# A change to a kernel

A Trainium2 kernel in raw Bass. Each change is traced through the code before it is run; then its result is given, and at the end why.

## The inputs

From the reference program:

~~~python
D_MODEL = 1024
BATCH = 1
SEQ = 2048
DEPTH = 1
HEAD_DIM = 64
N_HEADS_A = 8
N_HEADS_B = 8
WIDTH_A = N_HEADS_A * HEAD_DIM
WIDTH_B = N_HEADS_B * HEAD_DIM
MIX_WIDTH = WIDTH_A + WIDTH_B
IN_SIZES = (WIDTH_A, WIDTH_A, WIDTH_A, WIDTH_B, WIDTH_B, WIDTH_B, MIX_WIDTH)
IN_COLS = sum(IN_SIZES)
DILATED_CONFIGS = ((128, 1), (512, 4), (2048, 16))
BLK = 128
N_BUCKETS = 32
MAX_DISTANCE = 2048
LN_EPS = 1e-5
DEEPNORM_ALPHA = (2.0 * DEPTH) ** 0.25
DEEPNORM_BETA = (8.0 * DEPTH) ** -0.25
kernel_name = "hybrid_dilated_stickbreaking_deepnorm"
_drawn_inputs = setup_inputs
def setup_inputs(seed: int = 0) -> dict:
    key = jax.random.key(seed)
    ks = jax.random.split(key, 10)
    x = jax.random.normal(ks[0], (BATCH, SEQ, D_MODEL), jnp.float32)
    ln0_g = 1.0 + 0.02 * jax.random.normal(ks[1], (D_MODEL,), jnp.float32)
    ln0_b = 0.02 * jax.random.normal(ks[2], (D_MODEL,), jnp.float32)
    col_scale = np.ones((IN_COLS,), np.float32)
    offs = np.concatenate([[0], np.cumsum(IN_SIZES)])
    col_scale[offs[2]:offs[3]] = DEEPNORM_BETA
    col_scale[offs[5]:offs[6]] = DEEPNORM_BETA
    w_in = (jax.random.normal(ks[3], (DEPTH, D_MODEL, IN_COLS), jnp.float32)
            * (D_MODEL ** -0.5) * jnp.asarray(col_scale))
    w_out = (jax.random.normal(ks[4], (DEPTH, MIX_WIDTH, D_MODEL), jnp.float32)
             * (MIX_WIDTH ** -0.5) * DEEPNORM_BETA)
    b_out = 0.02 * jax.random.normal(ks[5], (DEPTH, D_MODEL), jnp.float32)
    ln_g = 1.0 + 0.02 * jax.random.normal(ks[6], (DEPTH, D_MODEL), jnp.float32)
    ln_b = 0.02 * jax.random.normal(ks[7], (DEPTH, D_MODEL), jnp.float32)
    rel_bias = 0.5 * jax.random.normal(ks[8], (N_BUCKETS, N_HEADS_A), jnp.float32)
    return {"x": x, "ln0_g": ln0_g, "ln0_b": ln0_b, "w_in": w_in, "w_out": w_out,
            "b_out": b_out, "ln_g": ln_g, "ln_b": ln_b, "rel_bias": rel_bias}
def setup_inputs(seed=0):
    import zlib
    import numpy as np
    out = dict(_drawn_inputs(seed))
    spreads = {}
    factors = {'ln0_b': 2.73, 'b_out': 3.228, 'ln_g': 2.74, 'ln_b': 2.868, 'rel_bias': 8.0}
    for name, (base, spread) in spreads.items():
        noise = np.random.default_rng([zlib.crc32(name.encode()), seed]).standard_normal(out[name].shape)
        drawn = base * np.exp(spread * noise) if base else spread * noise
        out[name] = __import__('jax').numpy.asarray(drawn.astype(out[name].dtype))
    for name, factor in factors.items():
        out[name] = (out[name] * factor).astype(out[name].dtype)
    return out
~~~

## The kernel

This version passes the check below. Parts that the changes do not touch are left out, as marked.

~~~python
from contextlib import ExitStack
import numpy as np
import concourse.bass as bass
from concourse import mybir
F32 = mybir.dt.float32
F32R = mybir.dt.float32r
ALU = mybir.AluOpType
ACT = mybir.ActivationFunctionType
T = 2048
D = 1024
DH = 64
HEADS = 8
WIDTH = HEADS * DH
IN_COLS = 6 * WIDTH + 2 * WIDTH
GATE_COL = 6 * WIDTH
P = 128
KD = D // P
TB = T // P
CH = 512
NCH = T // CH
QB = CH // P
# ... lines 22 to 25 left out
TOE = 3 * P
# ... lines 27 to 57 left out
def block_selector():
    sel = np.zeros((QB, CH), np.float32)
# ... lines 60 to 67 left out
class Memory:
    def __init__(self, nc, stack):
        self.nc, self.stack = nc, stack
        self.semaphores = []
    def sb(self, name, shape, dtype=F32):
        return self.stack.enter_context(self.nc.sbuf_tensor(name, shape, dtype))
    def ps(self, name, shape=(P, CH)):
        return self.stack.enter_context(self.nc.psum_tensor(name, list(shape), F32))
    def ring(self, name, n, shape, dtype=F32):
        return [self.sb(f"{name}{i}", shape, dtype) for i in range(n)]
    def banks(self, name, n):
        return [self.ps(f"{name}{i}") for i in range(n)]
    def sems(self, name, n):
        return [self.sem(f"{name}{i}") for i in range(n)]
    def sem(self, name):
        self.semaphores.append(self.stack.enter_context(self.nc.semaphore(name)))
        return self.semaphores[-1]
SEGMENTS = (("qk", 3 * WIDTH, 2 * WIDTH, 8), ("vb", 5 * WIDTH, 0, 4), ("va", 2 * WIDTH, 0, 4),
            ("gate", GATE_COL + WIDTH, WIDTH, 4), ("qk", 0, 0, 8), ("gate", GATE_COL, 0, 4))
# ... lines 87 to 94 stand in the diff
    GROUPS = [(t, ch) for ch in range(NCH) for t in range(LEAD)]
    GROUPS += [(t, ch) for t in range(LEAD, W_TILES) for ch in range(NCH)]
# ... lines 97 to 102 stand in the diff
        if kind in ("vb", "va"):
            V_INDEX[n] = len(V_INDEX)
    V_GROUPS = list(V_INDEX)
    STORES = {"qk": 2, "gate": 1, "vb": 1, "va": 6}
    VB_FIRST = next(n for n, kind in enumerate(KIND) if kind == "vb")
    VB_LAST = max(n for n, kind in enumerate(KIND) if kind == "vb")
    def stored_by(n):
        return 16 * sum(STORES[KIND[i]] for i in range(n % ST_SLOTS, n + 1, ST_SLOTS))
    def of_kind(n, kinds):
        return sum(k in kinds for k in KIND[:n + 1])
    with ExitStack() as stack:
# ... lines 114 to 123 left out
        st = m.ring("st", ST_SLOTS, [P, 2 * CH])
# ... lines 125 to 127 left out
        vend_t = m.sb("vend_t", [2 * TB, CH])
# ... lines 129 to 132 left out
        x_loaded = m.sems("x_loaded", X_SLOTS)
        col_loaded, toe_loaded = m.sem("col_loaded"), m.sem("toe_loaded")
        ident_step, rb_set = m.sem("ident_step"), m.sem("rb_set")
        stats_done, mv_done, var_done, rstd_done = (m.sem("stats_done"), m.sem("mv_done"), m.sem("var_done"),
# ... lines 137 to 144 stand in the diff
        wa_hi_done, wa_split, h_stored = m.sem("wa_hi_done"), m.sem("wa_split"), m.sem("h_stored")
        w_loaded, w_hi_done, w_split = m.sem("w_loaded"), m.sem("w_hi_done"), m.sem("w_split")
        proj_done = m.sem("proj_done")
        first_done, second_done = m.sem("first_done"), m.sem("second_done")
        vt_done, tin_done, vtp_done = m.sem("vt_done"), m.sem("tin_done"), m.sem("vtp_done")
        vend_hi, vend_done, vend_tp, vend_copied = (m.sem("vend_hi"), m.sem("vend_done"), m.sem("vend_tp"),
# ... lines 151 to 157 stand in the diff
            return x_sb[2 * (a % A_SLOTS) + part][:].rearrange("p (k c) -> p k c", k=KD)
        def raw_of(t):
# ... lines 160 to 165 stand in the diff
                if n >= X_SLOTS:
                    sp.wait_ge(tp_done, KD * ((n - X_SLOTS) // QB + 1))
                sp.dma_start(x_sb[n % X_SLOTS][:], x[n * P:(n + 1) * P, :]) \
                    .then_inc(x_loaded[n % X_SLOTS], 16)
            def load_w(t):
                if t >= LEAD:
                    sp.wait_ge(w_split, t)
                done = w_first_loaded[t] if t < LEAD else w_loaded
                sp.dma_start(raw_of(t), w_tiles[t]).then_inc(done, 16)
            def load_wa(a):
                if a == 0:
                    sp.wait_ge(toe_stored, 16 * 12)
                if a >= A_SLOTS:
                    sp.wait_ge(wa_stored[a % A_SLOTS], 32 * (a // A_SLOTS))
                sp.dma_start(wa_slot(a, 0), w_tiles[W_TILES + a]).then_inc(wa_loaded[a % A_SLOTS], 16)
            def store_wa(a):
                sp.wait_ge(wa_split, a + 1)
                for part in range(2):
                    sp.dma_start(wa_d[a, part], wa_slot(a, 1 - part)).then_inc(wa_stored[a % A_SLOTS], 16)
            def store_h(i):
# ... lines 186 to 213 stand in the diff
                load_w(t)
            load_x(4)
            load_x(5)
            sp.wait_ge(w_split, 2)
            load_x(6)
            sp.wait_ge(w_split, 3)
            load_x(7)
            load_w(LEAD)
            for g in range(1, NCH):
                if g + 1 < NCH:
# ... lines 224 to 233 stand in the diff
                    sp.dma_start(rb[0:N_BUCKETS, :], rel_bias).then_inc(toe_loaded, 16)
                    sp.wait_ge(tp_done, STEPS)
                    for c in range(3):
                        sp.dma_start(x_sb[c][0:N_BUCKETS + 1, 0:TOE], onehot[:, c * TOE:(c + 1) * TOE]) \
                            .then_inc(toe_loaded, 16)
# ... lines 239 to 245 stand in the diff
                    if n == place - 4:
                        load_wa(a)
                    if n == place + 1:
                        store_wa(a)
                if n == VB_LAST + 3:
                    sp.wait_ge(vend_copied, 1)
                    for a in range(2):
# ... lines 253 to 265 stand in the diff
            pool.wait_ge(rb_set, 1)
            pool.memset(rb[:], MASKED).then_inc(rb_set, 1)
            pool.memset(ident[:], 0.0).then_inc(ident_step, 1)
            pool.wait_ge(ident_step, 1)
            pool.affine_select(out=ident[:], in_=ident[:], compare_op=ALU.not_equal, fill=1.0,
                               base=0, pattern=[[-1, P]], channel_multiplier=1) \
                .then_inc(ident_step, 1)
            for n in range(TB):
# ... lines 274 to 279 left out
            pool.wait_ge(toe_out, 3)
            for c in range(3):
                pool.dma_start(toe_row_d[c], x_sb[3 + c][0:HEADS, 0:TOE]).then_inc(toe_sent, 16)
            pool.wait_ge(toe_sent, 16 * 3)
            PAIRED = [(c, h) for c in range(3) for h in range(0, HEADS, 2)]
            for first_of in range(0, len(PAIRED), X_SLOTS):
                some = PAIRED[first_of:first_of + X_SLOTS]
                for i, (c, h) in enumerate(some):
                    pool.dma_start(x_sb[i][:, 0:2 * TOE], toe_row_d[c, h:h + 2, :].rearrange("h u -> (h u)")
                                   .partition_broadcast(P)).then_inc(toe_spread, 16)
                pool.wait_ge(toe_spread, 16 * (first_of + len(some)))
                for i, (c, h) in enumerate(some):
                    pool.dma_start(toe_d[c, h:h + 2, :, :].rearrange("h p u -> p h u"),
                                   x_sb[i][:, 0:2 * TOE].rearrange("p (h u) -> p h u", h=2)).then_inc(toe_stored, 16)
                pool.wait_ge(toe_stored, 16 * (first_of + len(some)))
        @block.tensor
        def _(pe):
# ... lines 297 to 313 left out
            def wait_acc(n):
# ... lines 315 to 318 left out
                else:
                    pe.wait_ge(second_done, n + 1)
            def transpose_values(n):
                v = V_INDEX[n]
                pe.wait_ge(tin_done, v + 1)
                if v == 0:
                    pe.wait_ge(toe_out, 3)
                if v >= V_SLOTS:
                    pe.wait_ge(second_done, V_GROUPS[v - V_SLOTS] + 1)
# ... lines 328 to 368 left out
        def _(act):
# ... lines 370 to 387 left out
            def first(n):
                kind = KIND[n]
                if n >= ST_SLOTS:
                    act.wait_ge(st_stored[n % ST_SLOTS], stored_by(n - ST_SLOTS))
                if kind in ("vb", "va"):
                    v = V_INDEX[n]
                    act.wait_ge(vtp_done, v + 1)
                    dst = st[n % ST_SLOTS][:].bitcast(F32R).rearrange("p (q x) -> p q x", x=2 * DH)
                    src = vtp[v % V_SLOTS][:].rearrange("p (q d) -> p q d", d=DH)
# ... lines 397 to 399 left out
                hi = st[n % ST_SLOTS][:, 0:CH]
# ... lines 401 to 449 left out
        def _(dve):
# ... lines 451 to 471 left out
            def second(n):
                kind = KIND[n]
                dve.wait_ge(first_done, n + 1)
                if kind in ("vb", "va"):
                    v = V_INDEX[n]
                    dst = st[n % ST_SLOTS][:].rearrange("p (q x) -> p q x", x=2 * DH)
                    src = vtp[v % V_SLOTS][:].rearrange("p (q d) -> p q d", d=DH)
# ... lines 479 to 481 left out
                hi, lo = st[n % ST_SLOTS][:, 0:CH], st[n % ST_SLOTS][:, CH:2 * CH]
# ... lines 483 to 486 left out
                last.then_inc(second_done, 1)
# ... lines 488 to 535 left out
            for n in range(MAIN, len(GROUPS)):
# ... lines 537 to 543 left out
                if n not in V_INDEX:
                    second(n)
                if n in A_AT:
                    a = A_AT.index(n)
# ... lines 548 to 554 stand in the diff
    def __init__(self, nc, stack, h_hi, h_lo):
        m = Memory(nc, stack)
        hi, lo = h_hi[:].rearrange("p k c -> p (k c)"), h_lo[:].rearrange("p k c -> p (k c)")
        self.k_both, self.q_hi2, self.q_lo0 = [hi[:, 0:T]], [hi[:, T:2 * T]], [lo[:, 0:T]]
        self.bias = [lo[:, T + 6 * P * i:T + 6 * P * (i + 1)].bitcast(F32).rearrange("p (c u) -> p c u", c=3)
                     for i in range(2)]
        self.qk_loaded, self.bias_loaded = m.sems("a_qk_loaded", 2), m.sems("bias_loaded", 2)
        self.first_loaded, self.zeros_set = m.sem("a_first_loaded"), m.sem("a_q_zeros_set")
    def add_others(self, nc, stack, tail):
        m = Memory(nc, stack)
        for tiles, name in ((self.k_both, "k_both"), (self.q_hi2, "q_hi2"), (self.q_lo0, "q_lo0")):
            tiles.append(m.sb(name, [P, T], F32R)[:])
        self.k_res = {1: m.sb("k_res4", [P, T], F32R)}
        self.q_hi_res = {1: m.sb("q_hi_res4", [P, T], F32R), 2: tail.q_hi_res16}
        self.q_lo_res = {1: m.sb("q_lo_res4", [P, T], F32R), 2: tail.q_lo_res16}
    def set_zeros(self, pool, q_lo):
        pool.memset(q_lo[DH:P, :].bitcast(F32), 0.0).then_inc(self.zeros_set, 1)
    def order(self, pool, c, par, done):
        pairs = [(self.q_hi_res[c][:], self.q_hi2[par]), (self.q_lo_res[c][:], self.q_lo0[par])]
        if c == 1:
            pairs.append((self.k_res[c][:], self.k_both[par]))
        for dst, src in pairs:
            last = pool.tensor_copy(dst.rearrange("p (r m) -> p r m", r=DILATIONS[c]),
                                    src.bitcast(F32).rearrange("p (m r) -> p r m", r=DILATIONS[c]))
        last.then_inc(done, 1)
    def load_qk(self, sp, qk_hi_d, qk_lo_d, head, par, loaded, cols=slice(0, T)):
        q, k = head * DH, head * DH + WIDTH
        for tile, half, src, row in ((self.k_both, 0, qk_hi_d, k), (self.k_both, DH, qk_lo_d, k),
                                     (self.q_hi2, 0, qk_hi_d, q), (self.q_hi2, DH, qk_hi_d, q),
                                     (self.q_lo0, 0, qk_lo_d, q)):
            sp.dma_start(tile[par][half:half + DH, cols].bitcast(F32), src[bass.ds(row, DH), cols]) \
                .then_inc(loaded, 16)
    def load_bias(self, sp, toe_d, head, par):
        for c in range(3):
# ... lines 589 to 595 stand in the diff
    STEPS = len(UNITS) * QB
    GROUPS = HEADS * NCH
    LAST = [QB * n + QB - 1 for n, (h, g, c) in enumerate(UNITS) if c == 0]
    TRANSPOSE_LAG, HIGH_LAG, LOW_LAG, VALUES_LAG = 8, 8, 8, 11
    W_SLOTS, W_IN, Z_SLOTS, T_SLOTS, PART_SLOTS, Q_SLOTS = 12, 4, 2, 2, 4, 3
    Q_ROW, K_ROW = 2 * WIDTH, 3 * WIDTH
    A_GROUPS = A_TILES * NCH
    A_STEPS = A_GROUPS * KD * 3
    FIRST = KD * 3
# ... lines 605 to 611 left out
    def deal():
# ... lines 613 to 621 left out
        done, out = 0.227 * FIRST, []
# ... lines 623 to 629 left out
    FIRST_FREE = next(n for n in range(GROUPS) if LAST[n] > A_END[A_TILES * (NCH - 1) - 1])
    def a_group(a):
        kind, row, _ = TILES[W_TILES + a % A_TILES]
        return kind, row, a // A_TILES
    A_STORES = [2 if a_group(a)[0] == "qk" else 1 for a in range(A_GROUPS)]
    def a_stored_by(a):
# ... lines 636 to 654 stand in the diff
        zeros = m.sb("zeros", [P, CH])
        ones_above = m.sb("ones_above", [P, CH])
        z_ps, t_ps, o_ps = m.banks("z_ps", Z_SLOTS), m.banks("wt_ps", T_SLOTS), m.banks("o_ps", 2)
        acc = m.banks("proj_a", 2)
        k_loaded = [m.sems(f"kb{par}_loaded", NCH) for par in range(2)]
        dv_loaded = [m.sems(f"dv{par}_loaded", NCH) for par in range(2)]
        q_loaded, gate_loaded = m.sems("qb_loaded", Q_SLOTS), m.sems("b_gate_loaded", 2)
        v_end_loaded = m.sems("v_end_loaded", 2)
        sel_loaded, mask_loaded, sel_done = m.sem("sel_loaded"), m.sem("mask_loaded"), m.sem("sel_done")
        zeros_set, q_zeros_set = m.sem("b_zeros_set"), m.sem("b_q_zeros_set")
        wa_loaded, h_loaded = m.sems("wa_loaded", 2), m.sems("h_loaded", 2)
        a_done, a_first, a_second = m.sem("a_done"), m.sem("a_first"), m.sem("a_second")
        z_done, w_done, scan_done = m.sem("z_done"), m.sem("w_done"), m.sem("scan_done")
# ... lines 668 to 674 stand in the diff
                if h >= 2:
                    sp.wait_ge(z_done, QB_STEPS * (h - 1))
                cols = slice(c * CH, (c + 1) * CH)
                row = K_ROW + h * DH
                sp.dma_start(k_both[h % 2][0:DH, cols].bitcast(F32), qk_hi_d[row:row + DH, cols]) \
                    .then_inc(k_loaded[h % 2][c], 16)
                sp.dma_start(k_both[h % 2][DH:P, cols].bitcast(F32), qk_lo_d[row:row + DH, cols]) \
                    .then_inc(k_loaded[h % 2][c], 16)
            def load_q(n):
                if n >= Q_SLOTS:
                    sp.wait_ge(z_done, LAST[n - Q_SLOTS] + 1)
                h, g = divmod(n, NCH)
                row, cols = Q_ROW + h * DH, slice(g * CH, (g + 1) * CH)
                for dst, src in ((q_hi2[n % Q_SLOTS][0:DH, :], qk_hi_d), (q_hi2[n % Q_SLOTS][DH:P, :], qk_hi_d),
                                 (q_lo0[n % Q_SLOTS][0:DH, :], qk_lo_d)):
                    sp.dma_start(dst.bitcast(F32), src[row:row + DH, cols]).then_inc(q_loaded[n % Q_SLOTS], 16)
# ... lines 691 to 708 left out
            def store_y(n):
                h, g = divmod(n, NCH)
                sp.wait_ge(y_done, n + 1)
                sp.dma_start(y_d[WIDTH + h * DH:WIDTH + (h + 1) * DH, g * CH:(g + 1) * CH], y_sum[n % 2][:]) \
                    .then_inc(y_stored[n % 2], 16)
            def load_wa(a):
                if a >= 2:
                    sp.wait_ge(a_done, a - 1)
                for part, tile in enumerate((wa_hi, wa_lo)):
                    sp.dma_start(tile[a % 2][:].bitcast(F32), wa_d[a % A_TILES, part]).then_inc(wa_loaded[a % 2], 16)
            def load_h(ch, piece):
                sp.wait_ge(a_done, A_TILES * (ch - 1))
# ... lines 721 to 723 left out
                sp.dma_start(tile[:, ks, :].bitcast(F32), h_d[ch - 2, part, :, ks, :]).then_inc(h_loaded[ch % 2], 16)
            def store_a(a):
                kind, row, ch = a_group(a)
                cols = slice(ch * CH, (ch + 1) * CH)
                sp.wait_ge(a_second, a + 1)
                hi, lo = st[a % 2][:, 0:CH], st[a % 2][:, CH:2 * CH]
                if kind == "qk":
                    sp.dma_start(qk_hi_d[row:row + P, cols], hi).then_inc(a_stored[a % 2], 16)
                    sp.dma_start(qk_lo_d[row:row + P, cols], lo).then_inc(a_stored[a % 2], 16)
                else:
                    sp.dma_start(gate_d[row:row + P, cols], lo).then_inc(a_stored[a % 2], 16)
            def load_first(upto):
                cols = slice(0, T - CH) if upto < NCH else slice(T - CH, T)
                stored = A_TILES * (upto - 1) + 4
                sp.wait_ge(a_done, A_TILES * (NCH - 1))
                sp.wait_ge(a_stored[stored % 2], a_stored_by(stored))
# ... lines 740 to 770 left out
            for ch in (2, 3):
                for piece in range(2 * H_PIECES):
                    plan(A_END[A_TILES * (ch - 1) - 1] + 2 + 2 * piece, load_h, ch, piece)
# ... lines 774 to 787 stand in the diff
            load_gate(1)
            for s in range(STEPS + VALUES_LAG + 8):
                for what, args in later.get(s, ()):
# ... lines 791 to 798 stand in the diff
                if n == FIRST_FREE:
                    pool.wait_ge(a_done, A_TILES * (NCH - 1))
                    heads.set_zeros(pool, heads.q_lo0[0])
# ... lines 802 to 807 stand in the diff
                (h, g, c), i = UNITS[n // QB], n % QB
                group = h * NCH + g
                if c == g and i == 0:
                    pe.wait_ge(k_loaded[h % 2][g], 32 * (h // 2 + 1))
                    pe.wait_ge(q_loaded[group % Q_SLOTS], 48 * (group // Q_SLOTS + 1))
# ... lines 813 to 849 left out
            def project(steps):
                for step in steps:
# ... lines 852 to 854 left out
                    if rest == 0:
                        pe.wait_ge(wa_loaded[a % 2], 32 * (a // 2 + 1))
                        if ch >= 2 and a % A_TILES == 0:
# ... lines 858 to 860 left out
                    wt, ht = ((wa_hi, h_hi), (wa_hi, h_lo), (wa_lo, h_hi))[part]
                    last = pe.matmul(acc[a % 2][:], wt[a % 2][:, k, :], ht[ch % 2][:, k, :],
                                     start=rest == 0, stop=rest == KD * 3 - 1)
                    if rest == KD * 3 - 1:
# ... lines 865 to 870 stand in the diff
                    scores(s)
                if 0 <= s - TRANSPOSE_LAG < STEPS:
                    transpose_block(s - TRANSPOSE_LAG)
# ... lines 874 to 876 left out
        @block.scalar
        def _(act):
            def survive(n):
                act.wait_ge(z_done, n + 1)
                if n >= W_IN:
                    act.wait_ge(scan_done, n - W_IN + 1)
# ... lines 883 to 892 left out
            def copy_low(group):
# ... lines 894 to 896 left out
                act.activation(o_low[group % 2][:], o_ps[group % 2][DH:P, :], ACT.Copy).then_inc(low_copied, 1)
            def first(a):
                act.wait_ge(a_done, a + 1)
                if a >= 2:
                    act.wait_ge(a_stored[a % 2], a_stored_by(a - 2))
                hi = st[a % 2][:, 0:CH]
                if a_group(a)[0] == "qk":
# ... lines 904 to 909 stand in the diff
                if s < STEPS:
                    survive(s)
                for a in range(A_GROUPS):
# ... lines 913 to 916 left out
        @block.vector
        def _(dve):
            def scan(n):
# ... lines 920 to 922 left out
                if n >= W_SLOTS:
                    dve.wait_ge(t_done, QB * ((n - W_SLOTS) // QB) + QB)
# ... lines 925 to 940 left out
            def add_halves(group):
                dve.wait_ge(low_copied, group + 1)
                if group >= 2:
                    dve.wait_ge(y_stored[group % 2], 16 * (group // 2))
                dve.tensor_tensor(y_sum[group % 2][:], o_ps[group % 2][0:DH, :], o_low[group % 2][:],
                                  ALU.add).then_inc(sum_done, 1)
            def second(a):
                dve.wait_ge(a_first, a + 1)
                hi, lo = st[a % 2][:, 0:CH], st[a % 2][:, CH:2 * CH]
                if a_group(a)[0] == "qk":
                    dve.tensor_tensor(lo.bitcast(F32R), acc[a % 2][:], hi, ALU.subtract).then_inc(a_second, 1)
                else:
                    dve.tensor_tensor(lo, acc[a % 2][:], hi, ALU.mult).then_inc(a_second, 1)
            dve.memset(zeros[:], 0.0).then_inc(zeros_set, 1)
            dve.wait_ge(zeros_set, 1)
            dve.wait_ge(sel_loaded, 16)
            dve.tensor_copy(sel[:], y_sum[0][0:QB, :]).then_inc(sel_done, 1)
# ... lines 958 to 969 left out
def dilated_phase(nc, heads, tail, w_out, a_stored, all_stored, b_stored, all_y_stored, qk_hi_d, qk_lo_d, gate_d, va_d, toe_d, ident, y_d):
# ... lines 971 to 997 left out
    assert WEIGH_AT + 1 >= LAG_O
    NEG_SLOTS, SCORE_SLOTS, PART_SLOTS = 2, 4, 4
    BANKS_AFTER = [[bank for bank in range(OBANKS)
                    if bank in [bank_of(t[0], t[1]) for t in bunch if t[1] % 4 == 3]] for bunch, _ in BUNCHES]
    with ExitStack() as stack:
        m = Memory(nc, stack)
        heads.add_others(nc, stack, tail)
        k_both, q_hi2, q_lo0, bias = heads.k_both, heads.q_hi2, heads.q_lo0, heads.bias
        neg_s = m.ring("neg_s", NEG_SLOTS, [P, CH])
        prob = m.ring("prob", SCORE_SLOTS, [P, CH])
        PT_hi = m.ring("PT_hi", PART_SLOTS, [P, CH], F32R)
        PT_lo = m.ring("PT_lo", PART_SLOTS, [P, CH], F32R)
        o_low = m.ring("oa_low", 2, [P, 4, DH])
        va2, va0, va1 = (m.sb(f"va{c}", [P, TB, 2 * DH], F32R) for c in (2, 0, 1))
        v = [va0, va1, va2]
        rows, moved, gate, y_pos, term = tail.rows, tail.moved, tail.gate, tail.y_pos, tail.term
        neg_m, diff, weight, den, factor = tail.neg_m, tail.diff, tail.weight, tail.den, tail.factor
        s_ps, t_ps = m.banks("s_ps", 2), m.banks("pt_ps", 2)
        o_ps, y_ps = m.banks("oa_ps", 2), m.banks("y_ps", 2)
        move_d = [nc.dram_tensor(f"move{i}_d", [T, ROW], F32) for i in range(2)]
        qk_loaded, bias_loaded = heads.qk_loaded, heads.bias_loaded
        v_loaded = m.sems("va_loaded", 3)
        ordered, pool_passed = m.sem("a_ordered"), m.sem("a_pool_passed")
        gate_loaded, rows_back = tail.gate_loaded, tail.rows_back
        s_done, min_done, exp_done = m.sem("s_done"), m.sem("min_done"), m.sem("exp_done")
        pt_done, hi_done, lo_done = m.sem("pt_done"), m.sem("pt_hi_done"), m.sem("pt_lo_done")
        pv_done, low_copied, rows_done = m.sem("pv_done"), m.sem("oa_low_copied"), m.sem("rows_done")
# ... lines 1025 to 1031 left out
        y_stored = m.sem("a_y_stored")
# ... lines 1033 to 1035 left out
        tail.all_rows_back, tail.all_gates_loaded = MOVES * HEADS, 16 * PAIRS
        block = stack.enter_context(nc.Block())
# ... lines 1038 to 1046 left out
        def _(sp):
            def load_values(head, c):
                src = va_d[c][bass.ds(head, 1), :, :, :] if c < 2 else va_d[c][bass.ds(head, 1), :, :]
                src = src.rearrange(("o p n x -> (o p) (n x)", "o (p r) n x -> (o p) (r n x)", "o (p r) x -> (o p) (r x)")[c],
                                    p=P)
                sp.dma_start(v[c][:].bitcast(F32), src.rearrange("p (n x) -> p n x", x=2 * DH)).then_inc(v_loaded[c], 16)
            def finish(pair):
                for ch in range(NCH):
                    sp.wait_ge(gated, 2 + at(pair, NCH, ch + 1))
                    sp.dma_start(y_d[bass.ds(pair * P, P), ch * CH:(ch + 1) * CH],
                                 gate[:, ch * CH:(ch + 1) * CH]).then_inc(y_stored, 16)
                sp.wait_ge(y_stored, at(pair, 16 * NCH, 16 * NCH))
            def load_gate(pair):
                sp.dma_start(gate[:], gate_d[bass.ds(pair * P, P), :]).then_inc(gate_loaded, 16)
# ... lines 1061 to 1197 left out
        def _(act):
# ... lines 1199 to 1214 left out
            def copy_low(it, par, bank, b):
# ... lines 1216 to 1218 left out
                src = o_ps[n % 2][:].rearrange("p (i a d) -> p i a d", i=4, a=2)
# ... lines 1220 to 1238 left out
        def _(dve):
# ... lines 1240 to 1264 left out
            def add_halves(it, par, bank, b):
                n = par * OBANKS + bank
                dve.wait_ge(low_copied, 2 + at(it, 2 * OBANKS, n + 1))
                src = o_ps[n % 2][:].rearrange("p (i a d) -> p i a d", i=4, a=2)
# ... lines 1269 to 1320 left out
        def _(pool):
            def merge(it, par):
# ... lines 1323 to 1327 left out
                for c in range(3):
                    src = rows[par][:, 0, :, 0:DH] if c == 0 else moved[:, c - 1, :, 0:DH]
# ... lines 1330 to 1368 left out
class Tail:
    K_ORDER = (4, 5, 6, 7, 0, 1, 2, 3)
    FIRST, AHEAD, RAW = 3, 2, 3
    K_AHEAD = 4
    def __init__(self, nc, stack, h_hi, h_lo):
        m = Memory(nc, stack)
        self.rows = m.ring("rows", 2, [P, 3, TB, ROW])
        self.moved = m.sb("moved", [P, 2, TB, ROW])
        self.y_pos = m.sb("y_pos", [P, TB, P])
        self.term = m.sb("term", [P, TB, DH])
        self.gate = m.sb("gate_a", [P, T])
        self.neg_m = m.sb("neg_m", [P, TB])
        self.diff, self.weight, self.den, self.factor = (m.sb(name, [P, 3, TB])
                                                         for name in ("diff", "weight", "den", "factor"))
        self.q_hi_res16, self.q_lo_res16 = m.sb("q_hi_res16", [P, T], F32R), m.sb("q_lo_res16", [P, T], F32R)
        hi, lo = h_hi[:].rearrange("p k c -> p (k c)"), h_lo[:].rearrange("p k c -> p (k c)")
        self.wo_hi = [hi[:, i * D:(i + 1) * D] for i in range(self.AHEAD)]
        self.wo_lo = [hi[:, (self.AHEAD + i) * D:(self.AHEAD + i + 1) * D] for i in range(self.AHEAD)]
        tokens = self.FIRST * P
        self.y_raw, self.y_hi, self.y_lo = (
            tile[:, 0:self.K_AHEAD * tokens].rearrange("p (k t) -> p k t", t=tokens)
            for tile in (self.q_hi_res16, lo, self.q_lo_res16))
        mid = (KD - 1 - self.K_AHEAD) * tokens
        self.mid_hi, self.mid_lo = (
            lo[:, self.K_AHEAD * tokens + i * mid:self.K_AHEAD * tokens + (i + 1) * mid]
            .rearrange("p (k t) -> p k t", t=tokens) for i in range(2))
        self.wo_raw = [self.rows[0][:].rearrange("p c n x -> p (c n x)")[:, i * D:(i + 1) * D] for i in range(self.RAW)]
        self.rows_back, self.gate_loaded = m.sem("rows_back"), m.sem("gate_a_loaded")
        self.raw_loaded, self.y_loaded = m.sems("wo_raw_loaded", self.RAW), m.sem("y_ahead_loaded")
        self.ahead_hi, self.ahead_done = m.sem("ahead_hi"), m.sem("ahead_done")
# ... lines 1399 to 1419 left out
def output_phase(nc, tail, x, mv_all, rstd_all, y_d, w_out, ident, ln0_g, ln0_b, b_out, ln_g, ln_b, out):
    FIRST, AHEAD, RAW, K_ORDER, K_AHEAD = tail.FIRST, tail.AHEAD, tail.RAW, tail.K_ORDER, tail.K_AHEAD
# ... lines 1422 to 1427 left out
    Y_SLOTS = 2
    with ExitStack() as stack:
# ... lines 1430 to 1440 left out
        mv = m.ring("mv4_", 2, [P, 2])
        rstd = m.ring("rstd4_", 2, [P, 1])
        neg_half = m.sb("neg_half4", [P, 1])
        rows, moved, gate = tail.rows[1], tail.moved, tail.gate
# ... lines 1445 to 1471 left out
        block = stack.enter_context(nc.Block())
# ... lines 1473 to 1484 left out
        def _(sp):
            def load_y(n):
                if n >= FIRST + Y_SLOTS:
                    sp.wait_ge(y_split, n - FIRST - Y_SLOTS + 1)
                slot, cols = n % Y_SLOTS, slice(n * P, (n + 1) * P)
# ... lines 1490 to 1497 left out
            def store(n):
                sp.wait_ge(res_done, n + 1)
                sp.dma_start(out[n * P:(n + 1) * P, :], res[n % 2]).then_inc(stored[n % 2], 16)
# ... lines 1501 to 1528 left out
        def _(pool):
# ... lines 1530 to 1533 left out
            for c in range(3):
                src = rows[:, 0, :, 0:DH] if c == 0 else moved[:, c - 1, :, 0:DH]
# ... lines 1536 to 1588 left out
        def _(act):
# ... lines 1590 to 1596 left out
            def high_y(n):
                slot = n % Y_SLOTS
# ... lines 1599 to 1618 left out
        def _(dve):
# ... lines 1620 to 1659 left out
            def split_y(n):
                slot = n % Y_SLOTS
# ... lines 1662 to 1669 left out
            def add_base(n):
# ... lines 1671 to 1682 left out
                dve.bn_aggr(mv[n % 2][:], stats[n % 2][:]).then_inc(mv_done, 1)
            def normalise(n):
# ... lines 1685 to 1693 left out
                dve.scalar_tensor_tensor(r, r, rstd[n % 2][:], b_row, ALU.mult, ALU.add).then_inc(res_done, 1)
# ... lines 1695 to 1724 left out
def build(nc, x, ln0_g, ln0_b, w_tiles, w_out, b_out, ln_g, ln_b, rel_bias, onehot, selector, mask, out):
    toe_d = nc.dram_tensor("toe_d", [3, HEADS, P, TOE], F32)
    qk_hi_d = nc.dram_tensor("qk_hi_d", [4 * WIDTH, T], F32)
    qk_lo_d = nc.dram_tensor("qk_lo_d", [4 * WIDTH, T], F32)
    gate_d = nc.dram_tensor("gate_d", [2 * WIDTH, T], F32)
    va_d = [nc.dram_tensor("va1_d", [HEADS, P, TB, 2 * DH], F32), nc.dram_tensor("va4_d", [HEADS, CH, NCH, 2 * DH], F32),
            nc.dram_tensor("va16_d", [HEADS, T, 2 * DH], F32)]
    dv_d = nc.dram_tensor("dv_d", [T, HEADS, 2 * DH], F32)
    vend_d = nc.dram_tensor("vend_d", [TB, HEADS, 2, DH], F32)
    y_d = nc.dram_tensor("y_d", [2 * WIDTH, T], F32)
    wa_d = nc.dram_tensor("wa_d", [A_TILES, 2, P, KD, P], F32)
    h_d = nc.dram_tensor("h_d", [2, 2, P, KD, CH], F32)
    with ExitStack() as stack:
# ... lines 1738 to 1758 stand in the diff
                          va_d, toe_d, ident, y_d)
            output_phase(nc, tail, x, mv, rstd, y_d, w_out, ident, ln0_g, ln0_b, b_out, ln_g, ln_b, out)
def lay_out(x, w_in):
    w = np.asarray(w_in)[0]
    cols = [w[:, c:c + tiles * P] for _, c, _, tiles in SEGMENTS]
    w = np.concatenate(cols, axis=1).reshape(KD, P, len(TILES), P)
    return np.ascontiguousarray(np.asarray(x)[0]), np.ascontiguousarray(w.transpose(2, 1, 0, 3))
def kernel(x, ln0_g, ln0_b, w_in, w_out, b_out, ln_g, ln_b, rel_bias):
    from concourse import bacc
    from concourse.bass_utils import run_bass_kernel_spmd
    x2, w_tiles = lay_out(x, w_in)
# ... lines 1770 to 1785 left out
~~~

## The check

Each version is built for the chip and then run in the instruction-level simulator with its race detector on. The run must end, and the outputs must be finite and agree with the reference within bounds. A version can fail by a data race, a semaphore race, a deadlock, NaN or inf, wrong values, a read of memory that it has not written, or a refusal by the build. The simulator fills memory that was never written with NaN and refuses most reads of bytes that still belong to an earlier tile.

## Change 1, to the kernel above

~~~diff
--- before.py
+++ after.py
@@ -87,8 +87,9 @@
 TILES = [(kind, row + P * j, j) for kind, _, row, tiles in SEGMENTS for j in range(tiles)]
 W_TILES = 20
 A_TILES = len(TILES) - W_TILES
-def front_phase(nc, x, w_tiles, ln_g, ln_b, rel_bias, onehot, toe_d, qk_hi_d, qk_lo_d, gate_d, va_d, dv_d,
-                vend_d, wa_d, h_d, ident, mv, rstd, h_hi, h_lo):
+def front_phase(nc, block, x, w_tiles, ln_g, ln_b, rel_bias, onehot, toe_d, qk_hi_d, qk_lo_d, gate_d, va_d, dv_d,
+                vend_d, wa_d, h_d, toe_moves, ident, mv, rstd, h_hi, h_lo):
+    toe_sent, toe_spread, toe_stored = toe_moves
     LEAD = 3
     STEPS = NCH * KD
     X_SLOTS, W_SLOTS, ST_SLOTS, ACC_SLOTS, T_SLOTS, V_SLOTS = 8, 3, 2, 4, 2, 2
@@ -97,6 +98,7 @@
     MAIN = LEAD * NCH
     A_AT, A_SLOTS = (36, 38, 40, 42, 44, 46, 66, 68, 70, 72, 74, 76), 4
     H_FIRST = 26
+    LEFT = 2
     KIND = [TILES[t][0] for t, _ in GROUPS]
     V_INDEX = {}
     for n, kind in enumerate(KIND):
@@ -137,8 +139,7 @@
                                                     m.sem("rstd_done"))
         xh_done, tp_done = m.sem("xh_done"), m.sem("tp_done")
         full_done, hi_done, lo_done = m.sem("h_full_done"), m.sem("h_hi_done"), m.sem("h_lo_done")
-        toe_mm, toe_out, toe_stored = m.sem("toe_mm"), m.sem("toe_out"), m.sem("toe_stored")
-        toe_sent, toe_spread = m.sem("toe_sent"), m.sem("toe_spread")
+        toe_mm, toe_out = m.sem("toe_mm"), m.sem("toe_out")
         toe_row_d = nc.dram_tensor("toe_row_d", [3, HEADS, TOE], F32)
         w_first_loaded = m.sems("w_first_loaded", LEAD)
         wa_loaded, wa_stored = m.sems("wa_raw_loaded", A_SLOTS), m.sems("wa_stored", A_SLOTS)
@@ -151,7 +152,6 @@
                                                     m.sem("vend_copied"))
         vend_stored = m.sem("vend_stored")
         st_stored = m.sems("st_stored", ST_SLOTS)
-        block = stack.enter_context(nc.Block())
         def w_slot(t):
             return t % W_SLOTS
         def wa_slot(a, part):
@@ -160,6 +160,37 @@
             if 0 < t < LEAD:
                 return x_sb[X_SLOTS - LEAD + t][:].rearrange("p (k c) -> p k c", k=KD)
             return w_raw[:]
+        def store(sp, n):
+            t, ch = GROUPS[n]
+            kind, row, j = TILES[t]
+            cols = slice(ch * CH, (ch + 1) * CH)
+            sp.wait_ge(second_done, n + 1)
+            done = st_stored[n % ST_SLOTS]
+            hi, lo = st[n % ST_SLOTS][:, 0:CH], st[n % ST_SLOTS][:, CH:2 * CH]
+            if kind == "qk":
+                sp.dma_start(qk_hi_d[row:row + P, cols], hi).then_inc(done, 16)
+                sp.dma_start(qk_lo_d[row:row + P, cols], lo).then_inc(done, 16)
+            elif kind == "gate":
+                sp.dma_start(gate_d[row:row + P, cols], lo).then_inc(done, 16)
+            elif kind == "vb":
+                sp.dma_start(dv_d[cols, 2 * j:2 * j + 2, :].rearrange("(b p) h x -> p b (h x)", p=P),
+                             st[n % ST_SLOTS][:].rearrange("p (b y) -> p b y", b=QB)).then_inc(done, 16)
+            else:
+                src = st[n % ST_SLOTS][:].rearrange("p (b h x) -> p b h x", b=QB, h=2)
+                for hh in range(2):
+                    for dst in (va_d[0][2 * j + hh, :, ch * QB:(ch + 1) * QB, :],
+                                va_d[1][2 * j + hh, :, ch, :].rearrange("(b p) x -> p b x", p=P),
+                                va_d[2][2 * j + hh, cols, :].rearrange("(b p) x -> p b x", p=P)):
+                        sp.dma_start(dst, src[:, :, hh, :]).then_inc(done, 16)
+        def close(sp):
+            for n in range(len(GROUPS) - LEFT, len(GROUPS)):
+                store(sp, n)
+            for slot in range(ST_SLOTS):
+                sp.wait_ge(st_stored[slot], stored_by(len(GROUPS) - ST_SLOTS + slot))
+            sp.wait_ge(vend_stored, 16 * 2)
+            sp.wait_ge(h_stored, 16 * 4)
+            for slot in range(A_SLOTS):
+                sp.wait_ge(wa_stored[slot], 32 * A_TILES // A_SLOTS)
         @block.sync
         def _(sp):
             def load_x(n):
@@ -186,28 +217,6 @@
                 sp.wait_ge(lo_done, STEPS)
                 for part, h in enumerate((h_hi, h_lo)):
                     sp.dma_start(h_d[i, part], h[2 + i][:].bitcast(F32)).then_inc(h_stored, 16)
-            def store(n):
-                t, ch = GROUPS[n]
-                kind, row, j = TILES[t]
-                cols = slice(ch * CH, (ch + 1) * CH)
-                sp.wait_ge(second_done, n + 1)
-                done = st_stored[n % ST_SLOTS]
-                hi, lo = st[n % ST_SLOTS][:, 0:CH], st[n % ST_SLOTS][:, CH:2 * CH]
-                if kind == "qk":
-                    sp.dma_start(qk_hi_d[row:row + P, cols], hi).then_inc(done, 16)
-                    sp.dma_start(qk_lo_d[row:row + P, cols], lo).then_inc(done, 16)
-                elif kind == "gate":
-                    sp.dma_start(gate_d[row:row + P, cols], lo).then_inc(done, 16)
-                elif kind == "vb":
-                    sp.dma_start(dv_d[cols, 2 * j:2 * j + 2, :].rearrange("(b p) h x -> p b (h x)", p=P),
-                                 st[n % ST_SLOTS][:].rearrange("p (b y) -> p b y", b=QB)).then_inc(done, 16)
-                else:
-                    src = st[n % ST_SLOTS][:].rearrange("p (b h x) -> p b h x", b=QB, h=2)
-                    for hh in range(2):
-                        for dst in (va_d[0][2 * j + hh, :, ch * QB:(ch + 1) * QB, :],
-                                    va_d[1][2 * j + hh, :, ch, :].rearrange("(b p) x -> p b x", p=P),
-                                    va_d[2][2 * j + hh, cols, :].rearrange("(b p) x -> p b x", p=P)):
-                            sp.dma_start(dst, src[:, :, hh, :]).then_inc(done, 16)
             for n in range(4):
                 load_x(n)
             for t in range(LEAD):
@@ -224,10 +233,10 @@
                     for n in range(QB * (g + 1), QB * (g + 2)):
                         load_x(n)
                 for n in range(LEAD * (g - 1), LEAD * g):
-                    store(n)
+                    store(sp, n)
             for n in range(LEAD * (NCH - 1), LEAD * NCH):
-                store(n)
-            for n in range(MAIN, len(GROUPS)):
+                store(sp, n)
+            for n in range(MAIN, len(GROUPS) - LEFT + 1):
                 t, ch = GROUPS[n]
                 if n == MAIN:
                     sp.wait_ge(rb_set, 2)
@@ -239,7 +248,7 @@
                 if ch == 1 and t + 1 < W_TILES:
                     load_w(t + 1)
                 if n > MAIN:
-                    store(n - 1)
+                    store(sp, n - 1)
                 if n in (H_FIRST, H_FIRST + 4):
                     store_h((n - H_FIRST) // 4)
                 for a, place in enumerate(A_AT):
@@ -253,13 +262,6 @@
                         sp.dma_start(vend_d[:, :, a, :],
                                      vend_t[a * TB:(a + 1) * TB, :].rearrange("b (h d) -> b h d", h=HEADS)) \
                             .then_inc(vend_stored, 16)
-            store(len(GROUPS) - 1)
-            for slot in range(ST_SLOTS):
-                sp.wait_ge(st_stored[slot], stored_by(len(GROUPS) - ST_SLOTS + slot))
-            sp.wait_ge(vend_stored, 16 * 2)
-            sp.wait_ge(h_stored, 16 * 4)
-            for slot in range(A_SLOTS):
-                sp.wait_ge(wa_stored[slot], 32 * A_TILES // A_SLOTS)
         @block.gpsimd
         def _(pool):
             pool.memset(neg_half[:], -0.5).then_inc(rb_set, 1)
@@ -548,7 +550,16 @@
                     dve.wait_ge(wa_hi_done, a + 1)
                     dve.tensor_tensor(wa_slot(a, 0).bitcast(F32R), wa_slot(a, 0), wa_slot(a, 1),
                                       ALU.subtract).then_inc(wa_split, 1)
-        return m.semaphores
+        return FrontEnd(m.semaphores, close, second_done, len(GROUPS), h_stored, vend_copied, wa_stored,
+                        32 * A_TILES // A_SLOTS, w_split, W_TILES)
+class FrontEnd:
+    def __init__(self, spent, close, second_done, groups, h_stored, vend_copied, wa_stored, wa_counts, w_split, w_tiles):
+        self.spent, self.close = spent, close
+        self.second_done, self.groups = second_done, groups
+        self.h_stored, self.h_count = h_stored, 16 * 4
+        self.vend_copied = vend_copied
+        self.wa_stored, self.wa_counts = wa_stored, wa_counts
+        self.w_split, self.w_tiles = w_split, w_tiles
 class HeadTiles:
     QK_LOADS = 5
     FIRST_LOADS = 2 * QK_LOADS
@@ -589,7 +600,7 @@
             flat = toe_d[c, bass.ds(head, 1), :, :].rearrange("o a b -> o (a b)")
             band = flat[:, P - 1:P - 1 + P * (TOE - 1)].rearrange("o (i u) -> (o i) u", u=TOE - 1)
             sp.dma_start(self.bias[par][:, c, :], band[:, 0:2 * P]).then_inc(self.bias_loaded[par], 16)
-def stick_phase(nc, spent, heads, a_stored, y_stored, h_hi, h_lo, wa_d, h_d, qk_hi_d, qk_lo_d, gate_d, dv_d, vend_d,
+def stick_phase(nc, block, front, heads, a_stored, y_stored, h_hi, h_lo, wa_d, h_d, qk_hi_d, qk_lo_d, gate_d, dv_d, vend_d,
                 toe_d, selector, mask, ident, y_d):
     QB_STEPS = NCH * (NCH + 1) // 2 * QB
     UNITS = [(h, g, c) for h in range(HEADS) for g in range(NCH) for c in range(g, -1, -1)]
@@ -636,19 +647,23 @@
         return 16 * sum(A_STORES[a % 2:a + 1:2])
     with ExitStack() as stack:
         m = Memory(nc, stack)
-        wa_hi = m.ring("wa_hi", 2, [P, KD, P], F32R)
-        wa_lo = m.ring("wa_lo", 2, [P, KD, P], F32R)
-        st = m.ring("st_a", 2, [P, 2 * CH])
-        k_both = m.ring("kb_both", 2, [P, T], F32R)
-        q_hi2 = m.ring("qb_hi2", Q_SLOTS, [P, CH], F32R)
-        q_lo0 = m.ring("qb_lo0", Q_SLOTS, [P, CH], F32R)
-        dv = m.ring("dv", 2, [P, TB, 2 * DH], F32R)
-        v_end = m.ring("v_end", 2, [QB, NCH, 2 * DH], F32R)
-        gate = m.ring("gate", 2, [DH, CH])
         w = m.ring("w", W_IN, [P, CH])
         W = m.ring("W", W_SLOTS, [P, CH])
         WT_hi = m.ring("WT_hi", PART_SLOTS, [P, CH], F32R)
         WT_lo = m.ring("WT_lo", PART_SLOTS, [P, CH], F32R)
+        dv = m.ring("dv", 2, [P, TB, 2 * DH], F32R)
+        wa_hi, wa_lo, q_hi2, q_lo0, k_both = [], [], [], [], []
+        for slot in range(2):
+            wa_hi.append(m.sb(f"wa_hi{slot}", [P, KD, P], F32R))
+            wa_lo.append(m.sb(f"wa_lo{slot}", [P, KD, P], F32R))
+        k_both.append(m.sb("kb_both0", [P, T], F32R))
+        for slot in range(Q_SLOTS):
+            q_hi2.append(m.sb(f"qb_hi2{slot}", [P, CH], F32R))
+            q_lo0.append(m.sb(f"qb_lo0{slot}", [P, CH], F32R))
+        k_both.append(m.sb("kb_both1", [P, T], F32R))
+        st = m.ring("st_a", 2, [P, 2 * CH])
+        v_end = m.ring("v_end", 2, [QB, NCH, 2 * DH], F32R)
+        gate = m.ring("gate", 2, [DH, CH])
         o_low = m.ring("o_low", 2, [DH, CH])
         y_sum = m.ring("y_sum", 2, [DH, CH])
         sel = m.sb("sel", [QB, CH], F32R)
@@ -668,7 +683,6 @@
         t_done, hi_done, lo_done = m.sem("wt_done"), m.sem("wt_hi_done"), m.sem("wt_lo_done")
         av_done, low_copied, sum_done, y_done = (m.sem("b_av_done"), m.sem("o_low_copied"),
                                                  m.sem("y_sum_done"), m.sem("b_y_done"))
-        block = stack.enter_context(nc.Block())
         @block.sync
         def _(sp):
             def load_k(h, c):
@@ -774,14 +788,18 @@
             plan(A_END[A_TILES * (NCH - 1) - 1] + 6, load_first, NCH - 1)
             plan(A_END[A_TILES * (NCH - 1) - 1] + 8, load_first_bias)
             plan(A_END[A_TILES * (NCH - 1) + 4] + 8, load_first, NCH)
+            for slot in range(3):
+                sp.wait_ge(front.wa_stored[slot], front.wa_counts)
             load_wa(0)
             load_k(0, 0)
+            sp.wait_ge(front.wa_stored[3], front.wa_counts)
             load_q(0)
             sp.dma_start(ones_above[:], mask).then_inc(mask_loaded, 16)
-            sp.dma_start(y_sum[0][0:QB, :], selector).then_inc(sel_loaded, 16)
             load_wa(1)
             load_k(0, 1)
             load_q(1)
+            front.close(sp)
+            sp.dma_start(y_sum[0][0:QB, :], selector).then_inc(sel_loaded, 16)
             load_v_end(0)
             load_dv(0, 0)
             load_gate(0)
@@ -791,8 +809,8 @@
                     what(*args)
         @block.gpsimd
         def _(pool):
-            for semaphore in spent:
-                pool.sem_clear(semaphore)
+            pool.wait_ge(front.wa_stored[3], front.wa_counts)
+            pool.wait_ge(front.w_split, front.w_tiles)
             for slot in range(Q_SLOTS):
                 pool.memset(q_lo0[slot][DH:P, :].bitcast(F32), 0.0).then_inc(q_zeros_set, 1)
             for n in range(GROUPS):
@@ -802,6 +820,9 @@
                 pool.wait_ge(gate_loaded[n % 2], 16 * (n // 2 + 1))
                 pool.wait_ge(sum_done, n + 1)
                 pool.tensor_tensor(y_sum[n % 2][:], y_sum[n % 2][:], gate[n % 2][:], ALU.mult).then_inc(y_done, 1)
+                if n == 1:
+                    for semaphore in front.spent:
+                        pool.sem_clear(semaphore)
         @block.tensor
         def _(pe):
             def scores(n):
@@ -865,6 +886,8 @@
                         last.then_inc(a_done, 1)
             project(range(FIRST))
             pe.wait_ge(q_zeros_set, Q_SLOTS)
+            pe.wait_ge(front.vend_copied, 1)
+            pe.wait_ge(front.second_done, front.groups)
             for s in range(STEPS + VALUES_LAG):
                 share = range(DEALT[s - 1] if s else FIRST, DEALT[s]) if s < STEPS else ()
                 if s < STEPS:
@@ -904,6 +927,7 @@
                     act.activation(hi.bitcast(F32R), acc[a % 2][:], ACT.Copy).then_inc(a_first, 1)
                 else:
                     act.activation(hi, acc[a % 2][:], ACT.Sigmoid).then_inc(a_first, 1)
+            act.wait_ge(front.h_stored, front.h_count)
             for s in range(STEPS + VALUES_LAG + 2):
                 if 0 <= s - HIGH_LAG < STEPS:
                     high_part(s - HIGH_LAG)
@@ -1738,21 +1762,24 @@
         ident = stack.enter_context(nc.sbuf_tensor("ident", [P, P], F32))
         mv = stack.enter_context(nc.sbuf_tensor("mv", [P, TB, 2], F32))
         rstd = stack.enter_context(nc.sbuf_tensor("rstd", [P, TB], F32))
+        toe_moves = Memory(nc, stack).sems("toe_moves", 3)
         with ExitStack() as held:
             h_hi = [held.enter_context(nc.sbuf_tensor("h_hi0", [P, KD, CH], F32R))]
             h_lo = [held.enter_context(nc.sbuf_tensor("h_lo0", [P, KD, CH], F32R))]
             with ExitStack() as mixing:
                 h_hi.append(mixing.enter_context(nc.sbuf_tensor("h_hi1", [P, KD, CH], F32R)))
                 h_lo.append(mixing.enter_context(nc.sbuf_tensor("h_lo1", [P, KD, CH], F32R)))
+                block = mixing.enter_context(nc.Block())
                 with ExitStack() as front:
                     front_hi = h_hi + [front.enter_context(nc.sbuf_tensor(f"h_hi{ch}", [P, KD, CH], F32R)) for ch in (2, 3)]
                     front_lo = h_lo + [front.enter_context(nc.sbuf_tensor(f"h_lo{ch}", [P, KD, CH], F32R)) for ch in (2, 3)]
-                    spent = front_phase(nc, x, w_tiles, ln0_g, ln0_b, rel_bias, onehot, toe_d, qk_hi_d, qk_lo_d, gate_d,
-                                        va_d, dv_d, vend_d, wa_d, h_d, ident, mv, rstd, front_hi, front_lo)
+                    front_end = front_phase(nc, block, x, w_tiles, ln0_g, ln0_b, rel_bias, onehot, toe_d, qk_hi_d, qk_lo_d,
+                                            gate_d, va_d, dv_d, vend_d, wa_d, h_d, toe_moves, ident, mv, rstd, front_hi,
+                                            front_lo)
                 heads = HeadTiles(nc, held, h_hi[0], h_lo[0])
                 between = Memory(nc, held)
                 a_stored, b_stored = between.sems("a_stored", 2), between.sems("b_y_stored", 2)
-                all_stored, all_y_stored = stick_phase(nc, spent, heads, a_stored, b_stored, h_hi, h_lo, wa_d, h_d, qk_hi_d,
+                all_stored, all_y_stored = stick_phase(nc, block, front_end, heads, a_stored, b_stored, h_hi, h_lo, wa_d, h_d, qk_hi_d,
                                                        qk_lo_d, gate_d, dv_d, vend_d, toe_d, selector, mask, ident, y_d)
             tail = Tail(nc, held, h_hi[0], h_lo[0])
             dilated_phase(nc, heads, tail, w_out, a_stored, all_stored, b_stored, all_y_stored, qk_hi_d, qk_lo_d, gate_d,
~~~

### Trace

1. The hunks, in order.
- `front_phase` takes `block` and `toe_moves`. `LEFT = 2` is new.
- `toe_stored`, `toe_sent` and `toe_spread` leave the front's `m`, so they leave `spent`.
- The front's own `nc.Block()` is gone.
- `store` becomes `store(sp, n)`. `close` takes the last two stores and the final waits. The main loop ends at `len(GROUPS) - LEFT + 1`.
- The return value becomes `FrontEnd`.
- `stick_phase` shares the block, and its SBUF tiles are reordered.
- SP gets `wa_stored` waits, and `front.close(sp)` comes after `load_q(1)`. The selector load moves behind it.
- Pool waits on `wa_stored[3]` and `w_split`, and clears `spent` after group 1. PE waits on `vend_copied` and `second_done`. ACT waits on `h_stored`.
- `build` makes one block around both phases.

2. Store loop. There are 20 tiles times 4 chunks, 80 groups, and MAIN = 12. Stores 0 to 11 come before the loop. The new loop runs n = 12..78 and stores 12..77, and `close` stores 78 and 79, so each group is stored once. Work that n = 79 would have carried: `ch == 1` is false for chunk 3, the last `store_wa` is at 76 + 1 = 77, `H_FIRST + 4` is 30, and `VB_LAST + 3` is 50. Nothing is lost.

3. Which bytes do the stick tiles now cover? Per partition, h_hi2, h_hi3, h_lo2 and h_lo3 take 4 x 16 KiB = 64 KiB. The new leading tiles are w 8, W 24, WT_hi 8, WT_lo 8 and dv 16, also 64 KiB. Next come four wa tiles of 4 KiB, kb_both0 of 8 KiB, six q tiles of 2 KiB and kb_both1 of 8 KiB. The front's tile lines 114 to 123 are left out. The added waits fit x_sb (eight tiles of 4 KiB) first and w_raw after it: wa on x_sb 0..3, kb_both0 on 4..5, q slots 0 and 1 on 6..7, q slot 2 on w_raw.

4. Is `load_wa(0)` early? `wa_slot(a, part)` is `x_sb[2 * (a % 4) + part]`. Each slot serves three tiles at 32 a tile, so it ends at 96, and `32 * A_TILES // A_SLOTS` = 96. SP waits for slots 0, 1 and 2 before writing x_sb 0..5, and for slot 3 before the q load. `store_wa` itself waited on `wa_split`, so the ACT and DVE accesses are over. These are full counts, and the Trainium skill's DMA page says that only a full completion count means all data has landed. The same waits cover the DRAM reads of `wa_d`.

5. Do `load_k(0, 0)` and the q loads read qk_hi_d rows before their stores land? Those rows come from groups 0..31, and SP does not wait on `st_stored` until `close`. SP did wait for `second_done` 78 in `store(77)`. That needs `first_done` 78, and ACT's `first(77)` and `first(76)` waited for `stored_by(75)` and `stored_by(74)`. All stores up to 75 are complete on that chain. dv_d, vend_d and gate_d are loaded after `close`, which waits for the last stores. The suspicion closes.

6. Pool's memsets of `q_lo0` touch x_sb 6..7 and w_raw on this layout. `wa_stored[3]` at 96 closes the first two, and `w_split` at 20 means that DVE split the last of 20 front weights. kb_both1 would lie on the front's split weights, read by PE until group 79. It is first loaded for head 1, from the plan after `close`, whose `store(79)` waited for `second_done` 80.

7. The h region. ACT's `survive(0)` writes `w[0]` over h_hi2. ACT waited for `h_stored` 64, two calls of `store_h` times two DMAs times 16. `z_done` 1 comes from PE after all its front matmuls, so PE's reads are over too. DVE's W follows ACT's w, and WT follows from W. `load_dv(0, 0)` follows `close`, with `h_stored` and `second_done` 80 both met.

8. PSUM. `project(range(FIRST))` is 24 steps, only a = 0, into `acc[0]`, the seventh stick bank. It runs before the new PE waits. Is that bank still being read by ACT or DVE? The front has 4 accumulators, 2 transpose banks and 2 value banks, but the lines giving their order are left out. With accumulators first, bank 6 is a value bank, last used by group 63. The visible `wait_acc` branch waits on `second_done`; its index offset lies partly in lines left out, but reuse of four slots puts it near 76 at group 79, past 63. z, t and o banks are written only after `second_done` reaches 80 and `vend_copied` is met. The order of banks cannot be proved from the printed lines.

9. Small tiles. Stick offsets: 108 KiB through kb_both1, st_a to 116, v_end to 120, gate to 124, o_low to 128, y_sum to 132, sel to 134, then zeros and ones_above to 138 if line 655 follows directly. The selector into `y_sum[0]` moved behind `close`, which fits a front `st` lying there. The mask load into `ones_above` and DVE's memset of `zeros` still come before anything waits for `vend_stored`. Could they meet `vend_t`, which two DMAs read from group 50 on? Its address depends on lines 114 to 123 and 125 to 127, which are left out. This stays the open risk, with no printed overlap.

10. The clears. After n == 1 Pool has waited `sum_done` 2 and `gate_loaded[1]` 16. `load_gate(1)` is issued after `close`, so every SP wait on a front semaphore is past. `sum_done` 2 comes from DVE past its front code. It needs ACT's `copy_low(1)`, past the `h_stored` wait, and PE's group 1, past `vend_copied` and `second_done`. Pool's own waits precede the clears. The last increments on `st_stored`, `vend_stored`, `h_stored` and `wa_stored` are all waited for in `close`. The earlier `spent` clears stood at the start of the stick block beside its live semaphores, in a version that passes, so the stick semaphores are not the front's. `toe_moves` is never cleared, and its holder outlives the kernel's phases, so no reuse meets a stale count.

11. Deadlock? PE's first projection needs `wa_loaded[0]`, issued before `close`. `close` needs `second_done` 80, which needs only front work and `st_stored` from stores 76 and 77, both already issued by SP. DVE waits on `sel_loaded` only after its front work. ACT's `h_stored` comes from DMAs issued at n = 26 and 30. No cycle appears. Registering each engine twice on one block depends on builder behaviour that no printed line decides.

12. Weighing. Every visible overlap has a wait matched to it, with counts of 96, 64, 80 and 20 that come out exactly. The riskiest new accesses are `load_wa(0)` and the q tiles over x_sb, closed by `sp.wait_ge(front.wa_stored[slot], front.wa_counts)` and the `wa_stored[3]` wait. What remains is a possible race between the early mask or zeros writes and an unseen front tile, or in bank 6. The forecast is a pass, with a data race as the main alternative.

Verdict before the run: it passes the check (chance of passing: 73 in 100).

### Result

The version failed with a data race.

~~~text
RaceCondition: Single-core race (core 0)
WRITE(PT_lo2) without proper synchronization with prior op READ(st_a0) that updates a_stored0 to 640, but this WRITE only waited on a_stored0 >= 624. The prior op is SDMA packets on HWDGE queue of SP (qSPDynamicHW) engines 0,1,2,3,4,5,6,7,8,9,10,11,12,13,14,15 (#741 on engine 0).
Prior Instruction I-4785 :  SP DMACopy wait:S[a_second]>=47 out=[dt.float32@gate_d_set+525824:[[2048, 128], [1, 512]]] in=[dt.float32@st_a0_set+512:[[1024, 128], [1, 512]]] queue=qSPDynamicHW mode=Copy oob_is_err=True cce_op=AluOpType.bypass single_packet=False ant_dge_precooked=True  update:S[a_stored0]+=16
Current Instruction I-17470 : DVE TensorTensor wait:S[pv_done]>=3 out=[dt.float32r@PT_lo2_set:[[512, 128], [1, 512]]] in=[dt.float32@pt_ps0_set:[[512, 128], [1, 512]], dt.float32@PT_hi2_set:[[512, 128], [1, 512]]] op=AluOpType.subtract  update:S[pt_lo_done]++1
~~~

## Trying a fix

The message sets DVE's write of `PT_lo2` in `dilated_phase` against the store that SP issued after `a_second` 47. That is `store_a(46)`, a gate store reading the upper half of `st_a0`. Even groups make 10 stores a chunk, 40 in all, so this one brings `a_stored0` to 640; the 624 seen is `a_stored_by(44)`, the count ACT's `first(46)` waits for. The ring `st_a` moved from offset 16 to 108 KiB of the stick tiles, which set the fault off: another dilated tile now covers it, and no wait for the last store precedes its write. Group 47 leaves `st_a1` open likewise. The repair can finish both slots' stores before the phase ends. SP's end is the place, since closing the block orders every engine after it. Tiles from `o_low` on keep their offset of 124 KiB.

~~~diff
--- before.py
+++ after.py
@@ -808,4 +808,6 @@
                 for what, args in later.get(s, ()):
                     what(*args)
+            for slot in range(2):
+                sp.wait_ge(a_stored[slot], a_stored_by(A_GROUPS - 2 + slot))
         @block.gpsimd
         def _(pool):
~~~

Both waits ask for 640, the full count of each slot, after SP has likely issued all 48 groups' stores, so they cannot block. The end of the block carries that order to DVE and the other engines, as it did for the front's final waits before the change. No tile or semaphore is added. The risk is a second fault in the dilated or output phase that this race hid, or a planned store outside the loop's range. Chance of passing: 85 in 100.

The patched version passed the check.

The run confirms that full waits on both `a_stored` counts, placed at the end of SP's stick program, clear the race; it does not test the `st_a1` wait alone, and the patched version was not run on a chip. The patch cures the fault and keeps the shared block and the new tile order. It gives up any overlap of the last two `store_a` transfers with the next phase. That closing the block orders every engine is an inference.

## Why change 1 failed

The rule that decides the case is that a write over bytes that a DMA reads must be ordered after that read, by a wait for the DMA's full count or by another order that implies it. The Trainium skill's DMA page gives the reason for the full count, since no smaller value of that semaphore says that every engine's share is done.

Before the change `st_a` lay at 16 to 24 KiB of the stick tiles, above the 32 KiB of `h_hi1` and `h_lo1`, so 48 to 56 KiB past the point where `Tail` later starts. It now begins 140 KiB past that point. In `dilated_phase`, 72 KiB of tiles precede `PT_lo2`, on top of `Tail`. What protected the old place, whether a tile that is written late or one that is written after a wait, depends on `ROW` and on lines left out.

Chip harm is unclear. The store was probably long finished. Within one ring a later packet's write comes after an earlier packet's read, so the full count of a later store on the same rings may imply it, but the issue point of `store_a(46)` is not printed.

The trace in hindsight. Step 3 asked "Which bytes do the stick tiles now cover?" only against the front phase, and step 12 declared that every visible overlap had a wait, while its list of what remains left out the next phase. No step carried the new addresses forward to `dilated_phase`, which reuses the same SBUF after the stick phase's stack closes. Step 9 had computed `st_a` ending at 116 KiB. Comparing that with the tail and dilated tiles, and asking who waits for the last `store_a`, would have raised the race: `load_first` asks only for group 40, a count of 576.

The exact overlap needs `ROW`, which is not printed, but the displacement of 92 KiB and the lack of a printed wait for the last stores are visible.

Step 9's open worry about `zeros` and the mask load was not what the message reported, and the patched version passed with both left as they were. The counts 96, 64, 80 and 20 recount correctly. Step 8 names group 63 as the last user of bank 6, but under its own assumed order, with the value banks last, bank 6 is value slot 0, whose last group is 62. That does not change its argument.

To carry over. When a phase's SBUF tiles are reordered, compare their new addresses with the tiles of the following phase as well as the preceding one. For each tile that a last DMA may still read, find what orders the next phase's first write there after that read: a wait for the full count, or another order that implies it.
